# A change to a kernel

A Trainium2 kernel in Tile for eight cores. Each change is traced through the code before it is run; then its result is given, and at the end why.

## The inputs

From the reference program:

~~~python
D_MODEL = 1024
BATCH = 1
SEQ = 256
DEPTH = 1
HEAD_DIM = 64
N_HEADS_SWA = 8
N_KV_SWA = 2
GROUP_SWA = N_HEADS_SWA // N_KV_SWA
WINDOW = 128
N_HEADS_MOBA = 8
MOBA_BLOCK = 256
MOBA_TOPK = 3
MOBA_QCHUNK = 16
ROPE_THETA = 10000.0
N_EXPERTS = 32
TOP_K = 4
D_FF = D_MODEL
SWIGLU_LIMIT = 7.0
SWIGLU_ALPHA = 1.702
EXPERT_BLOCK = 256
LN_EPS = 1e-5
DEEPNORM_ALPHA = (2 * DEPTH) ** 0.25
DEEPNORM_BETA = (8 * DEPTH) ** -0.25
W_Q_SWA = N_HEADS_SWA * HEAD_DIM
W_KV_SWA = N_KV_SWA * HEAD_DIM
W_MOBA = N_HEADS_MOBA * HEAD_DIM
MIX_WIDTH = W_Q_SWA + W_MOBA
IN_WIDTH = W_Q_SWA + 2 * W_KV_SWA + 3 * W_MOBA
SPLITS = (W_Q_SWA, W_Q_SWA + W_KV_SWA, W_Q_SWA + 2 * W_KV_SWA,
          W_Q_SWA + 2 * W_KV_SWA + W_MOBA, W_Q_SWA + 2 * W_KV_SWA + 2 * W_MOBA)
kernel_name = 'hymba_style_swa_sink_moba_moe_deepnorm'
_drawn_inputs = setup_float32
def setup_float32(seed: int = 0) -> dict:
    key = jax.random.key(0)
    ks = jax.random.split(key, 16)
    f32 = jnp.float32
    def nrm(k, shape, scale):
        return scale * jax.random.normal(k, shape, f32)
    x = jax.random.normal(ks[0], (BATCH, SEQ, D_MODEL), f32)
    col_scale = jnp.concatenate([
        jnp.ones((W_Q_SWA + W_KV_SWA,), f32), jnp.full((W_KV_SWA,), DEEPNORM_BETA, f32),
        jnp.ones((2 * W_MOBA,), f32), jnp.full((W_MOBA,), DEEPNORM_BETA, f32)])
    w_in = nrm(ks[1], (DEPTH, D_MODEL, IN_WIDTH), D_MODEL ** -0.5) * col_scale
    b_in = nrm(ks[2], (DEPTH, IN_WIDTH), 0.02)
    sinks = nrm(ks[3], (DEPTH, N_HEADS_SWA), 1.0)
    w_out = nrm(ks[4], (DEPTH, MIX_WIDTH, D_MODEL), MIX_WIDTH ** -0.5 * DEEPNORM_BETA)
    b_out = nrm(ks[5], (DEPTH, D_MODEL), 0.02)
    ln1_g = 1.0 + nrm(ks[6], (DEPTH, D_MODEL), 0.02)
    ln1_b = nrm(ks[7], (DEPTH, D_MODEL), 0.02)
    w_router = nrm(ks[8], (DEPTH, D_MODEL, N_EXPERTS), D_MODEL ** -0.5)
    b_router = nrm(ks[9], (DEPTH, N_EXPERTS), 0.01)
    w1 = nrm(ks[10], (DEPTH, N_EXPERTS, D_MODEL, 2 * D_FF), D_MODEL ** -0.5 * DEEPNORM_BETA)
    b1 = nrm(ks[11], (DEPTH, N_EXPERTS, 2 * D_FF), 0.02)
    w2 = nrm(ks[12], (DEPTH, N_EXPERTS, D_FF, D_MODEL), D_FF ** -0.5 * DEEPNORM_BETA)
    b2 = nrm(ks[13], (DEPTH, N_EXPERTS, D_MODEL), 0.02)
    ln2_g = 1.0 + nrm(ks[14], (DEPTH, D_MODEL), 0.02)
    ln2_b = nrm(ks[15], (DEPTH, D_MODEL), 0.02)
    return {'x': x, 'w_in': w_in, 'b_in': b_in, 'sinks': sinks, 'w_out': w_out, 'b_out': b_out,
            'ln1_g': ln1_g, 'ln1_b': ln1_b, 'w_router': w_router, 'b_router': b_router,
            'w1': w1, 'b1': b1, 'w2': w2, 'b2': b2, 'ln2_g': ln2_g, 'ln2_b': ln2_b}
def setup_float32(seed=0):
    import zlib
    import numpy as np
    out = dict(_drawn_inputs(seed))
    spreads = {}
    factors = {'b_in': 4.051,
     'sinks': 8.0,
     'b_out': 2.744,
     'b_router': 6.232,
     'b1': 8.0,
     'b2': 6.227,
     'ln2_g': 2.885,
     'ln2_b': 2.865}
    for name, (base, spread) in spreads.items():
        noise = np.random.default_rng([zlib.crc32(name.encode()), seed]).standard_normal(out[name].shape)
        drawn = base * np.exp(spread * noise) if base else spread * noise
        out[name] = __import__('jax').numpy.asarray(drawn.astype(out[name].dtype))
    for name, factor in factors.items():
        out[name] = (out[name] * factor).astype(out[name].dtype)
    return out
def setup_inputs():
    return {k: jnp.asarray(v).astype(jnp.bfloat16) for k, v in setup_float32(0).items()}
~~~

## The kernel

This version passes the check below.

~~~python
import numpy as np
from concourse import mybir
import concourse.bass as bass
F32 = mybir.dt.float32
BF = mybir.dt.bfloat16
I32 = mybir.dt.int32
AF = mybir.ActivationFunctionType
OP = mybir.AluOpType
AX = mybir.AxisListType
NEG = -1.0e30
ALPHA = 2.0 ** 0.25
EPS = 1e-5
C = 64
def input_shard_spec():
    ax = ("core_a", "core_b", "hbm")
    return {
        "w1": (None, ax, None, None),
        "w2": (None, ax, None, None),
        "b1": (None, ax, None),
        "b2": (None, ax, None),
    }
def rope_tables():
    inv = 1.0 / (10000.0 ** (np.arange(0, 64, 2, dtype=np.float32) / 64.0))
    ang = np.arange(256, dtype=np.float32)[:, None] * inv[None, :].astype(np.float32)
    cos, sin = np.cos(ang).astype(np.float32), np.sin(ang).astype(np.float32)
    tab = np.concatenate([cos, -sin, sin], axis=1)
    return np.ascontiguousarray(tab.reshape(2, 128, 96).transpose(1, 0, 2))
def kernel(tc, ins, outs):
    nc = tc.nc
    pe, dve, act, pool, sp = nc.tensor, nc.vector, nc.scalar, nc.gpsimd, nc.sync
    x, w_in, b_in = ins["x"][0], ins["w_in"][0], ins["b_in"]
    w1, w2, b1, b2 = ins["w1"][0], ins["w2"][0], ins["b1"][0], ins["b2"][0]
    w_out = ins["w_out"][0]
    out = outs[0][0]
    SYNC = mybir.DependencyInfo(mybir.DependencyClass.Sync, mybir.DependencyReason.DATA)
    rope_d = nc.inline_tensor(rope_tables(), name="rope_tab")
    with (
        tc.sbuf_pool(name="cst", bufs=1) as cst,
        tc.sbuf_pool(name="wts", bufs=3) as wts,
        tc.psum_pool(name="pbig", bufs=3) as pbig,
        tc.psum_pool(name="psm", bufs=2) as psm,
    ):
        def big(name):
            return pbig.tile([128, 2, 512], F32, tag="big", name=name)
        def sm(shape, dt, name):
            return psm.tile(shape, dt, tag="sm", name=name)
        recvA = cst.tile([128, 4, 512], BF, name="recvA")
        hall = cst.tile([128, 2, 1024], BF, name="hall")
        gall = cst.tile([128, 2, 32], BF, name="gall")
        fin, recvY = hall, recvA
        with tc.collective(
            replica_groups=[list(range(8))],
            shared_outs=[recvA[:], hall[:], gall[:]],
            sems=8,
        ) as cc:
            s_rs1, s_h, s_g, s_y0, s_y1, s_y2, s_y3, s_fin = cc.sems
            att = tc.sbuf_pool(name="att", bufs=1)
            ap = att.__enter__()
            x_sb = ap.tile([128, 2, 1024], BF, name="x_sb")
            sp.dma_start(out=x_sb[:], in_=x.rearrange("(t p) d -> p t d", p=128))
            pid = nc.partition_id()
            g = pid // 4
            w_sb = ap.tile([128, 8, 6, 64], BF, name="w_sb")
            cols = [pid * 64, pid * 64 + 768, g * 64 + 512, pid * 64 + 1280, g * 64 + 640, pid * 64 + 1792]
            for s_ in range(6):
                (sp if s_ % 2 == 0 else act).dma_start(
                    out=w_sb[:, :, s_, :],
                    in_=w_in[:, bass.ds(cols[s_], 64)].rearrange("(k p) c -> p k c", p=128),
                )
            bfull = ap.tile([1, 2304], BF, name="bfull")
            act.dma_start(out=bfull[:], in_=b_in[:, :])
            rope = ap.tile([128, 2, 96], F32, name="rope")
            act.dma_start(out=rope[:], in_=rope_d[:, :, :])
            sink_b = ap.tile([128, 1], BF, name="sink_b")
            act.dma_start(out=sink_b[:], in_=ins["sinks"][0:1, bass.ds(pid, 1)].broadcast_to([128, 1]))
            wo = ap.tile([128, 1024], BF, name="wo")
            act.dma_start(out=wo[0:64, :], in_=w_out[bass.ds(pid * 64, 64), :])
            act.dma_start(out=wo[64:128, :], in_=w_out[bass.ds(pid * 64 + 512, 64), :])
            wd = []
            def wdma(out_ap, in_ap):
                d = sp.dma_start(out=out_ap, in_=in_ap)
                if len(wd) >= 3:
                    tc.add_manual_dep(d.ins, wd[-3].ins.name, SYNC, reason="throttle")
                wd.append(d)
            W1, W2 = [], []
            def w1_parts(e):
                a = wts.tile([128, 8, 2048], BF, tag="w1", name=f"w1_{e}")
                W1.append(a)
                return [(a[:, k, :], w1[e, k * 128:(k + 1) * 128, :]) for k in range(8)]
            def w2_parts(e, quarters, pool_, **kw):
                b = pool_.tile([128, 8, 1024], BF, name=f"w2_{e}", **kw)
                W2.append(b)
                v = w2[e].rearrange("(k p) f -> p k f", p=128)
                if not quarters:
                    return [(b[:, k:k + 2, :], v[:, k:k + 2, :]) for k in range(0, 8, 2)]
                ps = [(b[:, :, q * 256:(q + 1) * 256], v[:, :, q * 256:(q + 1) * 256]) for q in range(3)]
                return ps + [(b[:, k:k + 4, 768:1024], v[:, k:k + 4, 768:1024]) for k in (0, 4)]
            def load(parts):
                for o_, i_ in parts:
                    wdma(o_, i_)
            first = w1_parts(0)
            load(first[0:3])
            xo = ap.tile([32, 1024], BF, name="xo")
            sp.dma_start(out=xo[:], in_=x[bass.ds(pid * 32, 32), :])
            names = ("b_out", "ln1_g", "ln1_b", "ln2_g", "ln2_b")
            vec4 = ap.tile([4, 5, 256], BF, name="vec4")
            for n_, nm_ in enumerate(names):
                sp.dma_start(out=vec4[:, n_, :], in_=ins[nm_].rearrange("o (c j) -> (o c) j", c=4))
            wr_b = ap.tile([128, 8, 32], BF, name="wr_b")
            sp.dma_start(out=wr_b[:], in_=ins["w_router"][0].rearrange("(c p) e -> p c e", p=128))
            br_b = ap.tile([1, 32], BF, name="br_b")
            sp.dma_start(out=br_b[:], in_=ins["b_router"][:, :])
            b1_sb = cst.tile([8, 4, 256], BF, name="b1_sb")
            sp.dma_start(out=b1_sb[:], in_=b1.rearrange("e (f m) -> f e m", f=8))
            b2_sb = cst.tile([4, 1024], BF, name="b2_sb")
            sp.dma_start(out=b2_sb[:], in_=b2[:, :])
            load(first[3:])
            load(w2_parts(0, False, wts, tag="w2", bufs=2))
            load(w1_parts(1))
            load(w2_parts(1, False, wts, tag="w2", bufs=2))
            load(w1_parts(2))
            D = ap.tile([128, 128], F32, name="Dpw")
            pool.iota(D[:], pattern=[[-1, 128]], base=0, channel_multiplier=1, allow_small_or_imprecise_dtypes=True)
            ident = cst.tile([128, 128], BF, name="ident")
            dve.tensor_scalar(out=ident[:], in0=D[:], scalar1=0.0, scalar2=None, op0=OP.is_equal)
            ones = cst.tile([128, 128], BF, name="ones")
            dve.memset(ones[:], 1.0)
            mask = ap.tile([128, 2, 384], BF, name="mask")
            pool.memset(mask[:], 0.0)
            pool.affine_select(out=mask[:, :, 0:128], in_=mask[:, :, 0:128], pattern=[[0, 2], [-1, 128]], compare_op=OP.is_ge, fill=NEG, base=0, channel_multiplier=1)
            pool.affine_select(out=mask[:, :, 128:384], in_=mask[:, :, 128:384], pattern=[[0, 2], [-1, 256]], compare_op=OP.is_ge, fill=NEG, base=128, channel_multiplier=1)
            pool.affine_select(out=mask[:, 0, 128:384], in_=mask[:, 0, 128:384], pattern=[[1, 256]], compare_op=OP.is_gt, fill=NEG, base=0, channel_multiplier=-1)
            bin_sb = ap.tile([1, 6, 64], BF, name="bin_sb")
            for s_ in range(6):
                pool.tensor_copy(bin_sb[:, s_, :], bfull[:, bass.ds(cols[s_], 64)])
            xT = ap.tile([128, 8, 256], BF, name="xT")
            for t in range(2):
                pt = sm([128, 8, 128], BF, f"xTp{t}")
                for k in range(8):
                    pe.transpose(pt[:, k, :], x_sb[:, t, k * 128:(k + 1) * 128], ident[:])
                if t == 0:
                    dve.tensor_copy(xT[:, :, 0:128], pt[:])
                else:
                    act.copy(xT[:, :, 128:256], pt[:])
            qk = ap.tile([128, 2, 4, 64], BF, name="qk")
            v = ap.tile([128, 2, 128], BF, name="v")
            qkT = ap.tile([128, 2, 2, 128], BF, name="qkT")
            pj = big("proj")
            for t in range(2):
                for k in range(8):
                    pe.matmul(pj[:, t, 0:384], lhsT=xT[:, k, t * 128:(t + 1) * 128], rhs=w_sb[:, k].rearrange("p s c -> p (s c)"), start=(k == 0), stop=False)
                pe.matmul(pj[:, t, 0:384], lhsT=ones[0:1, 0:128], rhs=bin_sb[:].rearrange("o s c -> o (s c)"), start=False, stop=True)
                A = ap.tile([128, 8, 32], F32, name=f"ropeA{t}")
                B = ap.tile([128, 4, 2, 32], F32, name=f"ropeB{t}")
                dve.tensor_tensor(
                    out=A[:], in0=pj[:, t, 0:256].rearrange("p (h c) -> p h c", c=32),
                    in1=rope[:, t, 0:32].unsqueeze(1).broadcast_to([128, 8, 32]), op=OP.mult)
                sw = pj[:, t, 0:256].rearrange("p (h s c) -> p h s c", s=2, c=32)
                for s in range(2):
                    dve.tensor_tensor(
                        out=B[:, :, s, :], in0=sw[:, :, 1 - s, :],
                        in1=rope[:, t, 32 + 32 * s:64 + 32 * s].unsqueeze(1).broadcast_to([128, 4, 32]), op=OP.mult)
                dve.tensor_tensor(out=qk[:, t].rearrange("p h c -> p (h c)"), in0=A[:].rearrange("p h c -> p (h c)"),
                                  in1=B[:].rearrange("p h s c -> p (h s c)"), op=OP.add)
                act.copy(v[:, t, :], pj[:, t, 256:384])
                pt = sm([128, 2, 128], BF, f"qkTp{t}")
                for s in range(2):
                    pe.transpose(pt[:, s, :], qk[:, t, 2 * s:2 * s + 2, :].rearrange("p h c -> p (h c)"), ident[:])
                act.copy(qkT[:, t], pt[:])
            sink = ap.tile([128, 1], F32, name="sink")
            nsink = ap.tile([128, 1], F32, name="nsink")
            dve.tensor_copy(sink[:], sink_b[:])
            dve.tensor_scalar(out=nsink[:], in0=sink_b[:], scalar1=-1.0, scalar2=None, op0=OP.mult)
            p_sb = ap.tile([128, 2, 384], BF, name="p_sb")
            pT = ap.tile([128, 6, 128], BF, name="pT")
            oTp = [None, None]
            rng = [slice(0, 128), slice(128, 384)]
            scs = []
            for h in range(2):
                hp = slice(64 * h, 64 * h + 64)
                sc = big(f"scores{h}")
                scs.append(sc)
                for t in range(2):
                    w = 128 * (t + 1)
                    pe.matmul(sc[:, t, 0:w], lhsT=ident[:], rhs=mask[:, h, rng[t]], start=True, stop=False)
                    pe.matmul(sc[:, t, 0:w], lhsT=qkT[hp, t, 0, :], rhs=qkT[hp, 0:t + 1, 1, :], start=False, stop=True)
            for h in range(2):
                sc = scs[h]
                mx = ap.tile([128, 2], F32, name=f"mx{h}")
                for t in range(2):
                    dve.tensor_reduce(out=mx[:, t:t + 1], in_=sc[:, t, 0:128 * (t + 1)], axis=AX.X, op=OP.max)
                nm = ap.tile([128, 2], F32, name=f"nm{h}")
                if h == 0:
                    dve.tensor_scalar(out=nm[:], in0=mx[:], scalar1=-0.125, scalar2=nsink[:], op0=OP.mult, op1=OP.min)
                else:
                    dve.tensor_scalar(out=nm[:], in0=mx[:], scalar1=-0.125, scalar2=None, op0=OP.mult)
                den = ap.tile([128, 2], F32, name=f"den{h}")
                for t in range(2):
                    act.activation(p_sb[:, h, rng[t]], sc[:, t, 0:128 * (t + 1)], AF.Exp, bias=nm[:, t:t + 1], scale=0.125, accum_out=den[:, t:t + 1])
                if h == 0:
                    es = ap.tile([128, 2], F32, name="es")
                    act.activation(es[:], nm[:], AF.Exp, bias=sink[:])
                    dve.tensor_tensor(out=den[:], in0=den[:], in1=es[:], op=OP.add)
                rd = ap.tile([128, 2], F32, name=f"rd{h}")
                dve.reciprocal(rd[:], den[:])
                for t in range(2):
                    dve.tensor_scalar(out=p_sb[:, h, rng[t]], in0=p_sb[:, h, rng[t]], scalar1=rd[:, t:t + 1], scalar2=None, op0=OP.mult)
                ptp = sm([128, 3, 128], BF, f"pTp{h}")
                for j in range(3):
                    pe.transpose(ptp[:, j, :], p_sb[:, h, j * 128:(j + 1) * 128], ident[:])
                (dve.tensor_copy if h == 0 else act.copy)(pT[:, 3 * h:3 * h + 3], ptp[:])
            oTp = sm([128, 256], F32, "oTp")
            for h in range(2):
                op_ = slice(64 * h, 64 * h + 64)
                pe.matmul(oTp[op_, 0:128], lhsT=v[:, 0, op_], rhs=pT[:, 3 * h, :], start=True, stop=True)
                pe.matmul(oTp[op_, 128:256], lhsT=v[:, 0, op_], rhs=pT[:, 3 * h + 1, :], start=True, stop=False)
                pe.matmul(oTp[op_, 128:256], lhsT=v[:, 1, op_], rhs=pT[:, 3 * h + 2, :], start=False, stop=True)
            oT = ap.tile([128, 256], BF, name="oT")
            dve.tensor_copy(oT[:], oTp[:])
            mixs = ap.tile([128, 2, 1024], BF, name="mixs")
            for t in range(2):
                mp = big(f"mix{t}")
                for n in range(2):
                    pe.matmul(mp[:, n, :], lhsT=oT[:, t:256:2], rhs=wo[:, n * 512:(n + 1) * 512], start=True, stop=True)
                dve.tensor_copy(mixs[:, t, 0:512], mp[:, 0, :])
                act.copy(mixs[:, t, 512:1024], mp[:, 1, :])
            rA = recvA[:].rearrange("p a b -> p (a b)").rearrange("p (t d) -> p t d", t=2)
            inc = cc.remote_dma_broadcast_einops(rA, mixs[:], remote_sem=s_rs1, rearrange="R (S i) t d -> S (R i) t d", sizes={"S": 8})
            cc.wait_inc(s_rs1, inc, acquire=[recvA[:]])
            identf = cst.tile([128, 128], F32, name="identf")
            U = cst.tile([128, 128], BF, name="U")
            dve.tensor_scalar(out=identf[:], in0=D[:], scalar1=0.0, scalar2=None, op0=OP.is_equal)
            dve.tensor_scalar(out=U[:], in0=D[:], scalar1=0.0, scalar2=None, op0=OP.is_lt)
            epsr = cst.tile([1, 2], F32, name="epsr")
            dve.memset(epsr[:, 0:1], 0.0)
            dve.memset(epsr[:, 1:2], EPS)
            onesf = cst.tile([1, 128], F32, name="onesf")
            dve.memset(onesf[:], 1.0)
            Dm = ap.tile([128, 136], I32, name="Dm")
            pool.iota(Dm[:], pattern=[[-1, 136]], base=1031, channel_multiplier=8)
            selb = cst.tile([128, 136], BF, name="selb")
            dve.tensor_scalar(out=Dm[:], in0=Dm[:], scalar1=127, scalar2=None, op0=OP.bitwise_and)
            dve.tensor_scalar(out=selb[:], in0=Dm[:], scalar1=0.0, scalar2=None, op0=OP.is_equal)
            def sel(q):
                return selb[:, 7 - q:135 - q]
            Dx = ap.tile([32, 131], F32, name="Dx")
            pool.iota(Dx[:], pattern=[[-1, 131]], base=3, channel_multiplier=4, allow_small_or_imprecise_dtypes=True)
            selx = ap.tile([32, 131], BF, name="selx")
            dve.tensor_scalar(out=selx[:], in0=Dx[:], scalar1=0.0, scalar2=None, op0=OP.is_equal)
            Dq = ap.tile([4, 32, 4], F32, name="Dq")
            pool.iota(Dq[:], pattern=[[0, 32], [1, 4]], base=0, channel_multiplier=-1, allow_small_or_imprecise_dtypes=True)
            Q4 = ap.tile([4, 128], BF, name="Q4")
            dve.tensor_scalar(out=Q4[:], in0=Dq[:].rearrange("k a b -> k (a b)"), scalar1=0.0, scalar2=None, op0=OP.is_equal)
            Dg = ap.tile([128, 32, 4], F32, name="Dg")
            pool.iota(Dg[:], pattern=[[-4, 32], [0, 4]], base=0, channel_multiplier=1, allow_small_or_imprecise_dtypes=True)
            G4 = cst.tile([128, 128], F32, name="G4")
            Dgf = Dg[:].rearrange("p a b -> p (a b)")
            dve.tensor_scalar(out=G4[:], in0=Dgf, scalar1=0.0, scalar2=0.25, op0=OP.is_ge, op1=OP.mult)
            dve.scalar_tensor_tensor(out=G4[:], in0=Dgf, scalar=3.0, in1=G4[:], op0=OP.is_le, op1=OP.mult)
            wr = ap.tile([128, 8, 32], F32, name="wr")
            pool.tensor_copy(wr[:], wr_b[:])
            br = ap.tile([1, 32], F32, name="br")
            tie = ap.tile([1, 32], F32, name="tie")
            pool.iota(tie[:], pattern=[[1, 32]], base=0, channel_multiplier=0, allow_small_or_imprecise_dtypes=True)
            dve.scalar_tensor_tensor(out=br[:], in0=tie[:], scalar=-1.0e-7, in1=br_b[:], op0=OP.mult, op1=OP.add)
            iotaC = cst.tile([128, C], F32, name="iotaC")
            pool.iota(iotaC[:], pattern=[[1, C]], base=0, channel_multiplier=0, allow_small_or_imprecise_dtypes=True)
            De = ap.tile([8, 8, C], F32, name="De")
            pool.iota(De[:], pattern=[[-1, 8], [0, C]], base=0, channel_multiplier=1, allow_small_or_imprecise_dtypes=True)
            E8 = cst.tile([8, 8, C], BF, name="E8")
            pool.tensor_scalar(out=E8[:], in0=De[:], scalar1=0.0, scalar2=None, op0=OP.is_equal)
            xop = sm([128, 256], F32, "xop")
            for c in range(4):
                pe.matmul(xop[:], lhsT=selx[:, 3 - c:131 - c], rhs=xo[:, c * 256:(c + 1) * 256], start=(c == 0), stop=(c == 3))
            xr = ap.tile([128, 256], F32, name="xr")
            dve.tensor_scalar(out=xr[:], in0=xop[:], scalar1=ALPHA, scalar2=None, op0=OP.mult)
            vecs = {}
            for n_ in range(1, 5):
                vp = sm([128, 256], F32, f"vp{n_}")
                pe.matmul(vp[:], lhsT=Q4[:], rhs=vec4[:, n_, :], start=True, stop=True)
                vt = cst.tile([128, 256], F32, name="v_" + names[n_])
                act.copy(vt[:], vp[:])
                vecs[names[n_]] = vt
            def ln_prep(pfx):
                st = sm([128, 2], F32, pfx + "sp")
                pe.matmul(st[:], lhsT=onesf[:], rhs=epsr[:], start=True, stop=False)
                return st
            def layer_norm(zp, st, gname, pool_, pfx):
                st6 = pool_.tile([128, 6], F32, name=pfx + "st6")
                dve.bn_stats(out=st6[:], in_=zp)
                mv = pool_.tile([128, 2], F32, name=pfx + "mv")
                dve.bn_aggr(out=mv[:], in_=st6[:])
                dve.scalar_tensor_tensor(out=mv[:, 1:2], in0=mv[:, 0:1], scalar=mv[:, 0:1], in1=mv[:, 1:2], op0=OP.mult, op1=OP.add)
                pe.matmul(st[:], lhsT=G4[:], rhs=mv[:], start=False, stop=True)
                ms = pool_.tile([128, 2], F32, name=pfx + "ms")
                dve.tensor_copy(ms[:], st[:])
                m2 = pool_.tile([128, 1], F32, name=pfx + "m2")
                dve.tensor_scalar(out=m2[:], in0=ms[:, 0:1], scalar1=ms[:, 0:1], scalar2=ms[:, 1:2], op0=OP.mult, op1=OP.min)
                sd = pool_.tile([128, 1], F32, name=pfx + "sd")
                act.activation(sd[:], m2[:], AF.Sqrt, scale=-1.0, bias=ms[:, 1:2])
                tt = pool_.tile([128, 256], F32, name=pfx + "tt")
                dve.scalar_tensor_tensor(out=tt[:], in0=zp, scalar=ms[:, 0:1], in1=vecs[gname][:], op0=OP.subtract, op1=OP.mult)
                rstd = pool_.tile([128, 1], F32, name=pfx + "rstd")
                dve.reciprocal(rstd[:], sd[:])
                return tt, rstd
            st1 = ln_prep("l1")
            zp = sm([128, 256], F32, "z1p")
            pe.matmul(zp[:], lhsT=Q4[:], rhs=vec4[:, 0, :], start=True, stop=False)
            pe.matmul(zp[:], lhsT=identf[:], rhs=xr[:], start=False, stop=False)
            for t in range(2):
                for c in range(4):
                    q = t * 4 + c
                    pe.matmul(zp[:], lhsT=sel(q), rhs=rA[:, t, c * 256:(c + 1) * 256], start=False, stop=(q == 7))
            tt, rstd = layer_norm(zp[:], st1, "ln1_g", ap, "l1")
            hb = cst.tile([128, 256], BF, name="hb")
            dve.scalar_tensor_tensor(out=hb[:], in0=tt[:], scalar=rstd[:], in1=vecs["ln1_b"][:], op0=OP.mult, op1=OP.add)
            inc = cc.remote_dma_broadcast_einops(hall[:].rearrange("p t d -> p (t d)"), hb[:], remote_sem=s_h, repeat="R (i q) j -> S (R i) (q j)", sizes={"q": 8})
            cc.wait_inc(s_h, inc, acquire=[hall[:]])
            h32 = cst.tile([128, 256], F32, name="h32")
            dve.scalar_tensor_tensor(out=h32[:], in0=tt[:], scalar=rstd[:], in1=vecs["ln1_b"][:], op0=OP.mult, op1=OP.add)
            lg = sm([32, 32], F32, "lg")
            pe.matmul(lg[:], lhsT=onesf[:, 0:32], rhs=br[:], start=True, stop=False)
            hTp = big("hTp")
            hT = ap.tile([128, 2, 128], F32, name="hT")
            for k in range(2):
                pe.transpose(hTp[:, k, 0:128], h32[:, k * 128:(k + 1) * 128], identf[:])
            dve.tensor_copy(hT[:, 0, :], hTp[:, 0, 0:128])
            act.copy(hT[:, 1, :], hTp[:, 1, 0:128])
            for k in range(2):
                for c in range(4):
                    pe.matmul(lg[:], lhsT=hT[:, k, c:128:4], rhs=wr[:, c * 2 + k, :], start=False, stop=(c == 3 and k == 1))
            l_sb = ap.tile([32, 32], F32, name="l_sb")
            dve.tensor_copy(l_sb[:], lg[:])
            top8 = ap.tile([32, 8], F32, name="top8")
            dve.max(top8[:], l_sb[:])
            nmx = ap.tile([32, 1], F32, name="nmx")
            dve.tensor_scalar(out=nmx[:], in0=top8[:, 0:1], scalar1=-1.0, scalar2=None, op0=OP.mult)
            el = ap.tile([32, 32], F32, name="el")
            act.activation(el[:], l_sb[:], AF.Exp, bias=nmx[:])
            gs = ap.tile([32, 1], F32, name="gs")
            em = ap.tile([32, 32], F32, name="em")
            dve.scalar_tensor_tensor(out=em[:], in0=l_sb[:], scalar=top8[:, 3:4], in1=el[:], op0=OP.is_ge, op1=OP.mult, accum_out=gs[:])
            dve.reciprocal(gs[:], gs[:])
            gb = ap.tile([32, 32], BF, name="gb")
            dve.tensor_scalar(out=gb[:], in0=em[:], scalar1=gs[:], scalar2=None, op0=OP.mult)
            inc = cc.remote_dma_broadcast_einops(gall[:].rearrange("p t e -> p (t e)"), gb[:], remote_sem=s_g, repeat="R (i t) e -> S (R i) (t e)", sizes={"t": 2})
            cc.wait_inc(s_g, inc, acquire=[gall[:]])
            hr = cst.tile([128, 256], F32, name="hr")
            pool.tensor_scalar(out=hr[:], in0=h32[:], scalar1=ALPHA, scalar2=None, op0=OP.mult)
            att.__exit__(None, None, None)
            moe = tc.sbuf_pool(name="moe", bufs=1)
            mp_ = moe.__enter__()
            load(w2_parts(2, False, mp_))
            gl = mp_.tile([128, 2, 4], F32, name="gl")
            dve.tensor_copy(gl[:], gall[:, :, bass.ds(pid * 4, 4)])
            mk = mp_.tile([128, 2, 4], BF, name="mk")
            dve.tensor_scalar(out=mk[:], in0=gl[:], scalar1=0.0, scalar2=None, op0=OP.is_gt)
            posp = sm([128, 2, 4], F32, "posp")
            pe.matmul(posp[:, 0, :], lhsT=U[:], rhs=mk[:, 0, :], start=True, stop=True)
            pe.matmul(posp[:, 1, :], lhsT=U[:], rhs=mk[:, 1, :], start=True, stop=False)
            pe.matmul(posp[:, 1, :], lhsT=ones[:], rhs=mk[:, 0, :], start=False, stop=True)
            pos = mp_.tile([128, 2, 4], F32, name="pos")
            dve.tensor_copy(pos[:], posp[:])
            P = mp_.tile([128, 2, 4, C], BF, name="P")
            PG = mp_.tile([128, 2, 4, C], BF, name="PG")
            for t in range(2):
                for e in range(4):
                    dve.tensor_scalar(out=PG[:, t, e, :], in0=iotaC[:], scalar1=pos[:, t, e:e + 1], scalar2=gl[:, t, e:e + 1], op0=OP.is_equal, op1=OP.mult)
                dve.tensor_scalar(out=P[:, t], in0=PG[:, t], scalar1=0.0, scalar2=None, op0=OP.is_gt)
            xg = mp_.tile([128, 8, 4 * C], BF, name="xg")
            for kk in range(0, 8, 4):
                gp = big(f"gp{kk}")
                flat = gp[:].rearrange("p a b -> p (a b)")
                for k4 in range(4):
                    k = kk + k4
                    for t in range(2):
                        pe.matmul(flat[:, k4 * 256:(k4 + 1) * 256], lhsT=hall[:, t, k * 128:(k + 1) * 128], rhs=P[:, t].rearrange("p e c -> p (e c)"), start=(t == 0), stop=(t == 1))
                dve.tensor_copy(xg[:, kk:kk + 2, :].rearrange("p k c -> p (k c)"), flat[:, 0:512])
                act.copy(xg[:, kk + 2:kk + 4, :].rearrange("p k c -> p (k c)"), flat[:, 512:1024])
            load(w1_parts(3))
            load(w2_parts(3, True, wts, tag="w2", bufs=2))
            actT = [None] * 4
            def stage1(e):
                gl_ = big(f"GL{e}")
                for s in range(2):
                    pe.matmul(gl_[:, s, :], lhsT=b1_sb[:, e, s:256:2], rhs=E8[:].rearrange("p f c -> p (f c)"), start=True, stop=False, skip_group_check=True)
                for k in range(8):
                    for f in range(8):
                        for s in range(2):
                            pe.matmul(gl_[:, s, f * C:(f + 1) * C], lhsT=W1[e][:, k, 256 * f + s:256 * (f + 1):2], rhs=xg[:, k, e * C:(e + 1) * C],
                                      start=False, stop=(k == 7), skip_group_check=True)
                gt = mp_.tile([128, 512], F32, name=f"gt{e}", tag="gt")
                dve.tensor_scalar(out=gt[:], in0=gl_[:, 0, :], scalar1=7.0, scalar2=None, op0=OP.min)
                sg = mp_.tile([128, 512], F32, name=f"sg{e}", tag="sg")
                act.activation(sg[:], gt[:], AF.Sigmoid, scale=1.702)
                ln = mp_.tile([128, 512], F32, name=f"ln{e}", tag="ln")
                dve.tensor_scalar(out=ln[:], in0=gl_[:, 1, :], scalar1=7.0, scalar2=-7.0, op0=OP.min, op1=OP.max)
                dve.scalar_tensor_tensor(out=ln[:], in0=ln[:], scalar=1.0, in1=gt[:], op0=OP.add, op1=OP.mult)
                a_ = mp_.tile([128, 8, C], BF, name=f"actT{e}", tag="actT", bufs=4)
                dve.tensor_tensor(out=a_[:].rearrange("p f c -> p (f c)"), in0=ln[:], in1=sg[:], op=OP.mult)
                actT[e] = a_
            Ysb = [mp_.tile([128, 1024], BF, name=f"Y{pr}") for pr in range(2)]
            def stage2(pr, yp, cols):
                w = cols.stop - cols.start
                for f in range(8):
                    for s in range(2):
                        e = 2 * pr + s
                        pe.matmul(yp[s * C:(s + 1) * C, 0:w], lhsT=actT[e][:, f, :], rhs=W2[e][:, f, cols], start=(f == 0), stop=(f == 7), skip_group_check=True)
            stage1(0)
            PGT = mp_.tile([128, 2, 2, 128], BF, name="PGT")
            tp = sm([128, 2, 2, 128], BF, "PGTp")
            for pr in range(2):
                for t in range(2):
                    pe.transpose(tp[:, pr, t, :], PG[:, t, 2 * pr:2 * pr + 2, :].rearrange("p e c -> p (e c)"), ident[:])
            act.copy(PGT[:], tp[:])
            glb = mp_.tile([128, 2, 4], BF, name="glb")
            pool.tensor_copy(glb[:], gl[:])
            glT = mp_.tile([4, 2, 128], BF, name="glT")
            tp2 = sm([4, 2, 128], BF, "glTp")
            for t in range(2):
                pe.transpose(tp2[:, t, :], glb[:, t, :], ident[:])
            act.copy(glT[:], tp2[:])
            stage1(1)
            stage1(2)
            yp = big("Yp01")
            for n in range(2):
                ns = slice(n * 512, (n + 1) * 512)
                stage2(0, yp[:, n, :], ns)
                (dve.tensor_copy if n == 0 else act.copy)(Ysb[0][:, ns], yp[:, n, :])
            stage1(3)
            st2 = ln_prep("l2")
            z2p = sm([128, 256], F32, "z2p")
            pe.matmul(z2p[:], lhsT=identf[:], rhs=hr[:], start=True, stop=False)
            rY = recvY[:]
            s_y = [s_y0, s_y1, s_y2, s_y3]
            for q in range(4):
                qs = slice(q * 256, (q + 1) * 256)
                yq = big(f"yq{q}")
                for t in range(2):
                    pe.matmul(yq[:, t, 0:256], lhsT=glT[:, t, :], rhs=b2_sb[:, qs], start=True, stop=False)
                    pe.matmul(yq[:, t, 0:256], lhsT=PGT[:, 0, t, :], rhs=Ysb[0][:, qs], start=False, stop=False)
                yp = big(f"Yp23_{q}")
                stage2(1, yp[:, 0, :], qs)
                dve.tensor_copy(Ysb[1][:, qs], yp[:, 0, 0:256])
                for t in range(2):
                    pe.matmul(yq[:, t, 0:256], lhsT=PGT[:, 1, t, :], rhs=Ysb[1][:, qs], start=False, stop=True)
                ys = mp_.tile([128, 2, 256], BF, name=f"ys{q}", tag="ys", bufs=2)
                dve.tensor_copy(ys[:, 0, :], yq[:, 0, 0:256])
                act.copy(ys[:, 1, :], yq[:, 1, 0:256])
                rq = rY[:, q, :].rearrange("p (t j) -> p t j", t=2)
                inc = cc.remote_dma_broadcast_einops(rq, ys[:], remote_sem=s_y[q], rearrange="R (S i) t j -> S (R i) t j", sizes={"S": 8})
                cc.wait_inc(s_y[q], inc, acquire=[rY[:, q, :]])
                for t in range(2):
                    pe.matmul(z2p[:], lhsT=sel(t * 4 + q), rhs=rq[:, t, :], start=False, stop=(q == 3 and t == 1))
            tt, rstd = layer_norm(z2p[:], st2, "ln2_g", mp_, "l2")
            ob = mp_.tile([128, 256], BF, name="ob")
            dve.scalar_tensor_tensor(out=ob[:], in0=tt[:], scalar=rstd[:], in1=vecs["ln2_b"][:], op0=OP.mult, op1=OP.add)
            inc = cc.remote_dma_broadcast_einops(fin[:].rearrange("p t d -> p (t d)"), ob[:], remote_sem=s_fin, repeat="R (i q) j -> S (R i) (q j)", sizes={"q": 8})
            cc.wait_inc(s_fin, inc, acquire=[fin[:]])
        sp.dma_start(out=out.rearrange("(p t) d -> p t d", t=2), in_=fin[:])
        moe.__exit__(None, None, None)
~~~

## The check

Each version is built for the chip and then run in the instruction-level simulator with its race detector on. The run must end, and the outputs must be finite and agree with the reference within bounds. A version can fail by a data race, a semaphore race, a deadlock, NaN or inf, wrong values, a read of memory that it has not written, or a refusal by the build. The simulator fills memory that was never written with NaN and refuses most reads of bytes that still belong to an earlier tile. Tile gives a tile its slot at its first write; tiles of one tag take their slots in the order in which the code first writes them, while other ready work may be reordered; a deadlock over slots is found when the kernel is built.

## Change 1, to the kernel above

~~~diff
--- before.py
+++ after.py
@@ -51,9 +51,9 @@
         with tc.collective(
             replica_groups=[list(range(8))],
             shared_outs=[recvA[:], hall[:], gall[:]],
-            sems=8,
+            sems=6,
         ) as cc:
-            s_rs1, s_h, s_g, s_y0, s_y1, s_y2, s_y3, s_fin = cc.sems
+            s_rs1, s_h, s_g, s_y0, s_y1, s_fin = cc.sems
             att = tc.sbuf_pool(name="att", bufs=1)
             ap = att.__enter__()
             x_sb = ap.tile([128, 2, 1024], BF, name="x_sb")
@@ -99,22 +99,21 @@
                 for o_, i_ in parts:
                     wdma(o_, i_)
             first = w1_parts(0)
-            load(first[0:3])
+            names = ("b_out", "ln1_g", "ln1_b", "ln2_g", "ln2_b")
             xo = ap.tile([32, 1024], BF, name="xo")
-            sp.dma_start(out=xo[:], in_=x[bass.ds(pid * 32, 32), :])
-            names = ("b_out", "ln1_g", "ln1_b", "ln2_g", "ln2_b")
             vec4 = ap.tile([4, 5, 256], BF, name="vec4")
-            for n_, nm_ in enumerate(names):
-                sp.dma_start(out=vec4[:, n_, :], in_=ins[nm_].rearrange("o (c j) -> (o c) j", c=4))
             wr_b = ap.tile([128, 8, 32], BF, name="wr_b")
-            sp.dma_start(out=wr_b[:], in_=ins["w_router"][0].rearrange("(c p) e -> p c e", p=128))
             br_b = ap.tile([1, 32], BF, name="br_b")
-            sp.dma_start(out=br_b[:], in_=ins["b_router"][:, :])
             b1_sb = cst.tile([8, 4, 256], BF, name="b1_sb")
-            sp.dma_start(out=b1_sb[:], in_=b1.rearrange("e (f m) -> f e m", f=8))
             b2_sb = cst.tile([4, 1024], BF, name="b2_sb")
-            sp.dma_start(out=b2_sb[:], in_=b2[:, :])
-            load(first[3:])
+            small = [(xo[:], x[bass.ds(pid * 32, 32), :]), (wr_b[:], ins["w_router"][0].rearrange("(c p) e -> p c e", p=128))]
+            small += [(vec4[:, n_, :], ins[nm_].rearrange("o (c j) -> (o c) j", c=4)) for n_, nm_ in enumerate(names)]
+            small += [(br_b[:], ins["b_router"][:, :]), (b1_sb[:], b1.rearrange("e (f m) -> f e m", f=8)), (b2_sb[:], b2[:, :])]
+            load(first[0:2])
+            for n_ in range(6):
+                for o_, i_ in small[2 * n_:2 * n_ + 2]:
+                    sp.dma_start(out=o_, in_=i_)
+                load(first[2 + n_:3 + n_])
             load(w2_parts(0, False, wts, tag="w2", bufs=2))
             load(w1_parts(1))
             load(w2_parts(1, False, wts, tag="w2", bufs=2))
@@ -291,9 +290,9 @@
                 mv = pool_.tile([128, 2], F32, name=pfx + "mv")
                 dve.bn_aggr(out=mv[:], in_=st6[:])
                 dve.scalar_tensor_tensor(out=mv[:, 1:2], in0=mv[:, 0:1], scalar=mv[:, 0:1], in1=mv[:, 1:2], op0=OP.mult, op1=OP.add)
-                pe.matmul(st[:], lhsT=G4[:], rhs=mv[:], start=False, stop=True)
+                pe.matmul(st, lhsT=G4[:], rhs=mv[:], start=False, stop=True)
                 ms = pool_.tile([128, 2], F32, name=pfx + "ms")
-                dve.tensor_copy(ms[:], st[:])
+                dve.tensor_copy(ms[:], st)
                 m2 = pool_.tile([128, 1], F32, name=pfx + "m2")
                 dve.tensor_scalar(out=m2[:], in0=ms[:, 0:1], scalar1=ms[:, 0:1], scalar2=ms[:, 1:2], op0=OP.mult, op1=OP.min)
                 sd = pool_.tile([128, 1], F32, name=pfx + "sd")
@@ -311,7 +310,7 @@
                 for c in range(4):
                     q = t * 4 + c
                     pe.matmul(zp[:], lhsT=sel(q), rhs=rA[:, t, c * 256:(c + 1) * 256], start=False, stop=(q == 7))
-            tt, rstd = layer_norm(zp[:], st1, "ln1_g", ap, "l1")
+            tt, rstd = layer_norm(zp[:], st1[:], "ln1_g", ap, "l1")
             hb = cst.tile([128, 256], BF, name="hb")
             dve.scalar_tensor_tensor(out=hb[:], in0=tt[:], scalar=rstd[:], in1=vecs["ln1_b"][:], op0=OP.mult, op1=OP.add)
             inc = cc.remote_dma_broadcast_einops(hall[:].rearrange("p t d -> p (t d)"), hb[:], remote_sem=s_h, repeat="R (i q) j -> S (R i) (q j)", sizes={"q": 8})
@@ -355,11 +354,13 @@
             dve.tensor_copy(gl[:], gall[:, :, bass.ds(pid * 4, 4)])
             mk = mp_.tile([128, 2, 4], BF, name="mk")
             dve.tensor_scalar(out=mk[:], in0=gl[:], scalar1=0.0, scalar2=None, op0=OP.is_gt)
-            posp = sm([128, 2, 4], F32, "posp")
+            posp = sm([128, 3, 4], F32, "posp")
             pe.matmul(posp[:, 0, :], lhsT=U[:], rhs=mk[:, 0, :], start=True, stop=True)
             pe.matmul(posp[:, 1, :], lhsT=U[:], rhs=mk[:, 1, :], start=True, stop=False)
             pe.matmul(posp[:, 1, :], lhsT=ones[:], rhs=mk[:, 0, :], start=False, stop=True)
-            pos = mp_.tile([128, 2, 4], F32, name="pos")
+            pe.matmul(posp[:, 2, :], lhsT=ones[:], rhs=mk[:, 0, :], start=True, stop=False)
+            pe.matmul(posp[:, 2, :], lhsT=ones[:], rhs=mk[:, 1, :], start=False, stop=True)
+            pos = mp_.tile([128, 3, 4], F32, name="pos")
             dve.tensor_copy(pos[:], posp[:])
             P = mp_.tile([128, 2, 4, C], BF, name="P")
             PG = mp_.tile([128, 2, 4, C], BF, name="PG")
@@ -377,41 +378,47 @@
                         pe.matmul(flat[:, k4 * 256:(k4 + 1) * 256], lhsT=hall[:, t, k * 128:(k + 1) * 128], rhs=P[:, t].rearrange("p e c -> p (e c)"), start=(t == 0), stop=(t == 1))
                 dve.tensor_copy(xg[:, kk:kk + 2, :].rearrange("p k c -> p (k c)"), flat[:, 0:512])
                 act.copy(xg[:, kk + 2:kk + 4, :].rearrange("p k c -> p (k c)"), flat[:, 512:1024])
+            big("skip")
             load(w1_parts(3))
             load(w2_parts(3, True, wts, tag="w2", bufs=2))
-            actT = [None] * 4
-            def stage1(e):
-                gl_ = big(f"GL{e}")
+            def stage1(e, gl_, w1t, xe):
                 for s in range(2):
                     pe.matmul(gl_[:, s, :], lhsT=b1_sb[:, e, s:256:2], rhs=E8[:].rearrange("p f c -> p (f c)"), start=True, stop=False, skip_group_check=True)
                 for k in range(8):
                     for f in range(8):
                         for s in range(2):
-                            pe.matmul(gl_[:, s, f * C:(f + 1) * C], lhsT=W1[e][:, k, 256 * f + s:256 * (f + 1):2], rhs=xg[:, k, e * C:(e + 1) * C],
+                            pe.matmul(gl_[:, s, f * C:(f + 1) * C], lhsT=w1t[:, k, 256 * f + s:256 * (f + 1):2], rhs=xe(k),
                                       start=False, stop=(k == 7), skip_group_check=True)
-                gt = mp_.tile([128, 512], F32, name=f"gt{e}", tag="gt")
+                gt = mp_.tile([128, 512], F32, name="gt", tag="gt")
                 dve.tensor_scalar(out=gt[:], in0=gl_[:, 0, :], scalar1=7.0, scalar2=None, op0=OP.min)
-                sg = mp_.tile([128, 512], F32, name=f"sg{e}", tag="sg")
+                sg = mp_.tile([128, 512], F32, name="sg", tag="sg")
                 act.activation(sg[:], gt[:], AF.Sigmoid, scale=1.702)
-                ln = mp_.tile([128, 512], F32, name=f"ln{e}", tag="ln")
+                ln = mp_.tile([128, 512], F32, name="ln", tag="ln")
                 dve.tensor_scalar(out=ln[:], in0=gl_[:, 1, :], scalar1=7.0, scalar2=-7.0, op0=OP.min, op1=OP.max)
                 dve.scalar_tensor_tensor(out=ln[:], in0=ln[:], scalar=1.0, in1=gt[:], op0=OP.add, op1=OP.mult)
-                a_ = mp_.tile([128, 8, C], BF, name=f"actT{e}", tag="actT", bufs=4)
+                a_ = mp_.tile([128, 8, C], BF, name="actT", tag="actT", bufs=4)
                 dve.tensor_tensor(out=a_[:].rearrange("p f c -> p (f c)"), in0=ln[:], in1=sg[:], op=OP.mult)
-                actT[e] = a_
-            Ysb = [mp_.tile([128, 1024], BF, name=f"Y{pr}") for pr in range(2)]
-            def stage2(pr, yp, cols):
+                return a_
+            def xe_of(e):
+                return lambda k: xg[:, k, e * C:(e + 1) * C]
+            def stage2(yp, jobs, cols):
                 w = cols.stop - cols.start
-                for f in range(8):
+                n_ = len(jobs[0])
+                for i in range(n_):
                     for s in range(2):
-                        e = 2 * pr + s
-                        pe.matmul(yp[s * C:(s + 1) * C, 0:w], lhsT=actT[e][:, f, :], rhs=W2[e][:, f, cols], start=(f == 0), stop=(f == 7), skip_group_check=True)
-            stage1(0)
-            PGT = mp_.tile([128, 2, 2, 128], BF, name="PGT")
-            tp = sm([128, 2, 2, 128], BF, "PGTp")
-            for pr in range(2):
-                for t in range(2):
-                    pe.transpose(tp[:, pr, t, :], PG[:, t, 2 * pr:2 * pr + 2, :].rearrange("p e c -> p (e c)"), ident[:])
+                        a_, w_, f = jobs[s][i]
+                        pe.matmul(yp[s * C:(s + 1) * C, 0:w], lhsT=a_[:, f, :], rhs=w_[:, f, cols], start=(i == 0), stop=(i == n_ - 1), skip_group_check=True)
+            def pair(a0, u0, a1, u1):
+                return [[(a0, u0, f) for f in range(8)], [(a1, u1, f) for f in range(8)]]
+            def single(a_, u):
+                return [[(a_, u, f) for f in range(s, 8, 2)] for s in range(2)]
+            a0 = stage1(0, big("GL0"), W1[0], xe_of(0))
+            PGT = mp_.tile([128, 3, 2, 128], BF, name="PGT")
+            tp = sm([128, 3, 2, 128], BF, "PGTp")
+            for t in range(2):
+                pe.transpose(tp[:, 0, t, :], PG[:, t, 0:2, :].rearrange("p e c -> p (e c)"), ident[:])
+                for s in range(2):
+                    pe.transpose(tp[:, 1 + s, t, :], PG[:, t, 2 + s:3 + s, :].broadcast_to([128, 2, C]), ident[:])
             act.copy(PGT[:], tp[:])
             glb = mp_.tile([128, 2, 4], BF, name="glb")
             pool.tensor_copy(glb[:], gl[:])
@@ -420,39 +427,56 @@
             for t in range(2):
                 pe.transpose(tp2[:, t, :], glb[:, t, :], ident[:])
             act.copy(glT[:], tp2[:])
-            stage1(1)
-            stage1(2)
-            yp = big("Yp01")
-            for n in range(2):
-                ns = slice(n * 512, (n + 1) * 512)
-                stage2(0, yp[:, n, :], ns)
-                (dve.tensor_copy if n == 0 else act.copy)(Ysb[0][:, ns], yp[:, n, :])
-            stage1(3)
-            st2 = ln_prep("l2")
-            z2p = sm([128, 256], F32, "z2p")
-            pe.matmul(z2p[:], lhsT=identf[:], rhs=hr[:], start=True, stop=False)
-            rY = recvY[:]
-            s_y = [s_y0, s_y1, s_y2, s_y3]
+            a1 = stage1(1, big("GL1"), W1[1], xe_of(1))
+            a2 = stage1(2, big("GL2"), W1[2], xe_of(2))
+            yT = [big(f"yT{t}") for t in range(2)]
+            bigC = big("bigC")
+            Ysb = mp_.tile([128, 3, 1024], BF, name="Ysb")
+            def bias():
+                for n in range(2):
+                    for t in range(2):
+                        pe.matmul(yT[t][:, n, :], lhsT=glT[:, t, :], rhs=b2_sb[:, n * 512:(n + 1) * 512], start=True, stop=False, skip_group_check=True)
+            def scatter(y, pg, cols, stop=False):
+                for t in range(2):
+                    pe.matmul(yT[t][:].rearrange("p a b -> p (a b)")[:, cols], lhsT=pg(t), rhs=y[:, cols], start=False, stop=stop, skip_group_check=True)
+            halves = [slice(0, 512), slice(512, 1024)]
+            for g_, jobs in enumerate((pair(a0, W2[0], a1, W2[1]), single(a2, W2[2]))):
+                for n in range(2):
+                    yp = sm([128, 512], F32, f"Yp{g_}{n}")
+                    stage2(yp, jobs, halves[n])
+                    (dve.tensor_copy if n == 0 else act.copy)(Ysb[:, g_, halves[n]], yp[:])
+            bias()
+            for g_ in range(2):
+                for n in range(2):
+                    scatter(Ysb[:, g_], lambda t: PGT[:, g_, t, :], halves[n])
+            a3 = stage1(3, bigC, W1[3], xe_of(3))
+            z2p, st2 = bigC[:, 0, 0:256], bigC[:, 1, 0:2]
+            pe.matmul(st2, lhsT=onesf[:], rhs=epsr[:], start=True, stop=False)
+            pe.matmul(z2p, lhsT=identf[:], rhs=hr[:], start=True, stop=False)
+            ysA = mp_.tile([128, 3, 2, 256], BF, name="ysA")
+            ysB = mp_.tile([128, 1, 2, 256], BF, name="ysB")
+            job3 = single(a3, W2[3])
+            def receive(q, last):
+                for t in range(2):
+                    pe.matmul(z2p, lhsT=sel(t * 4 + q), rhs=recvY[:, q, t * 256:(t + 1) * 256], start=False, stop=(last and t == 1))
             for q in range(4):
                 qs = slice(q * 256, (q + 1) * 256)
-                yq = big(f"yq{q}")
-                for t in range(2):
-                    pe.matmul(yq[:, t, 0:256], lhsT=glT[:, t, :], rhs=b2_sb[:, qs], start=True, stop=False)
-                    pe.matmul(yq[:, t, 0:256], lhsT=PGT[:, 0, t, :], rhs=Ysb[0][:, qs], start=False, stop=False)
-                yp = big(f"Yp23_{q}")
-                stage2(1, yp[:, 0, :], qs)
-                dve.tensor_copy(Ysb[1][:, qs], yp[:, 0, 0:256])
-                for t in range(2):
-                    pe.matmul(yq[:, t, 0:256], lhsT=PGT[:, 1, t, :], rhs=Ysb[1][:, qs], start=False, stop=True)
-                ys = mp_.tile([128, 2, 256], BF, name=f"ys{q}", tag="ys", bufs=2)
-                dve.tensor_copy(ys[:, 0, :], yq[:, 0, 0:256])
-                act.copy(ys[:, 1, :], yq[:, 1, 0:256])
-                rq = rY[:, q, :].rearrange("p (t j) -> p t j", t=2)
-                inc = cc.remote_dma_broadcast_einops(rq, ys[:], remote_sem=s_y[q], rearrange="R (S i) t j -> S (R i) t j", sizes={"S": 8})
-                cc.wait_inc(s_y[q], inc, acquire=[rY[:, q, :]])
-                for t in range(2):
-                    pe.matmul(z2p[:], lhsT=sel(t * 4 + q), rhs=rq[:, t, :], start=False, stop=(q == 3 and t == 1))
-            tt, rstd = layer_norm(z2p[:], st2, "ln2_g", mp_, "l2")
+                yp = sm([128, 256], F32, f"Yp3_{q}")
+                stage2(yp, job3, qs)
+                dve.tensor_copy(Ysb[:, 2, qs], yp[:])
+                scatter(Ysb[:, 2], lambda t: PGT[:, 2, t, :], qs, stop=(q == 3))
+                ys = ysA[:, q] if q < 3 else ysB[:, 0]
+                for t in range(2):
+                    (act.copy if t == 1 else dve.tensor_copy)(ys[:, t, :], yT[t][:].rearrange("p a b -> p (a b)")[:, qs])
+                if q == 2:
+                    inc = cc.remote_dma_broadcast_einops(recvY[:, 0:3, :].rearrange("p q f -> p (q f)"), ysA[:].rearrange("p q t j -> p (q t j)"), remote_sem=s_y0, rearrange="R (S i) f -> S (R i) f", sizes={"S": 8})
+                    cc.wait_inc(s_y0, inc, acquire=[recvY[:, 0:3, :]])
+            inc = cc.remote_dma_broadcast_einops(recvY[:, 3, :], ysB[:].rearrange("p q t j -> p (q t j)"), remote_sem=s_y1, rearrange="R (S i) f -> S (R i) f", sizes={"S": 8})
+            for q in range(3):
+                receive(q, False)
+            cc.wait_inc(s_y1, inc, acquire=[recvY[:, 3, :]])
+            receive(3, True)
+            tt, rstd = layer_norm(z2p, st2, "ln2_g", mp_, "l2")
             ob = mp_.tile([128, 256], BF, name="ob")
             dve.scalar_tensor_tensor(out=ob[:], in0=tt[:], scalar=rstd[:], in1=vecs["ln2_b"][:], op0=OP.mult, op1=OP.add)
             inc = cc.remote_dma_broadcast_einops(fin[:].rearrange("p t d -> p (t d)"), ob[:], remote_sem=s_fin, repeat="R (i q) j -> S (R i) (q j)", sizes={"q": 8})
~~~

### Trace

1. The diff in order.
   - Semaphores go from 8 to 6; `s_y2` and `s_y3` are gone.
   - Small input loads are gathered in `small` and interleaved with the pieces of `first`.
   - `layer_norm` takes `st` as an access pattern.
   - `posp`/`pos` grow to [128,3,4].
   - `big("skip")` is added and never written.
   - `stage1` takes its PSUM tile, weights and slicer as arguments; `gt`, `sg`, `ln`, `actT` get constant names.
   - `stage2` takes job lists: `pair` for experts 0/1, `single` for 2 and for 3.
   - `PGT`/`tp` become [128,3,2,128], with a broadcast transpose input.
   - `yT0`, `yT1`, `bigC` hold the tag `big`; `Yp*` move to tag `sm`; `z2p` and `st2` become parts of `bigC`.
   - Four exchanges become two, from `ysA` (3 quarters) and `ysB` (1).

2. Loads. `small` has 2+5+3 = 10 entries. For `n_`=0 it issues `small[0:2]` then `first[2:3]`; for `n_`=4, `small[8:10]` then `first[6:7]`; for `n_`=5, an empty slice then `first[7:8]`. With `load(first[0:2])`, all eight pieces and all ten small tensors go out once. `vec4[:, n_, :]` still follows `names`, so `vec4[:, 0, :]` is `b_out`. The throttle chain `wd[-3]` sees the same sequence. Closed.

3. `posp`. Three groups share one bank: 3*4*4 = 48 bytes. Column group 0 is finished before group 1's `start=True`, and group 1 before group 2's. As the Trainium skill's PSUM page states, a first matmul clears bits over the bank and not data, so the finished values stay. Group 2 is started, then accumulated. The whole tile is written before `dve.tensor_copy(pos[:], posp[:])`. `pos[:, 2, :]` has no reader, which is harmless.

4. Slots of tag `big`: 3 slots of 4 KiB, two banks each; `psm` has the other two banks. First writes come in the order gp0, gp4, GL0, GL1, GL2, yT0, yT1, bigC. Can the three long-lived tiles starve something? yT0 needs GL0's slot, freed after the reads into `gt` and `ln`; yT1 needs GL1's, bigC needs GL2's. No `big` tile is first written after bigC, so nothing waits on yT0, yT1 or bigC. `big("skip")` has no write, so it never takes a slot.

5. Slots of tag `sm`: `posp`, `tp`, `tp2`, `Yp00`, `Yp01`, `Yp10`, `Yp11`, `Yp3_0..3`, two slots. `tp` is 3*2*128*2 = 1536 bytes, `Yp` 512*4 = 2048 bytes; each fits a bank. Each is drained by a copy that depends only on its own matmuls. `st2` and `z2p` used to hold both slots here and no longer do, so `Yp3_q` has room.

6. Weight slots. W1[3] takes W1[0]'s slot after GL0's matmuls. W2[3] takes W2[0]'s after the `pair` jobs, which need a0, a1, W2[0], W2[1] only. None waits for W2[3]. W2[2] is in `mp_`. No cycle.

7. `single(a2, W2[2])`. Row half s=0 receives f = 0,2,4,6, and s=1 receives f = 1,3,5,7, four matmuls each, `start` at i=0 and `stop` at i=3. The halves are partitions 0-63 and 64-127, so different quadrants; a start in one does not clear the other. The two partial sums of one expert must then be added. `PGT[:, 1, t, :]` is the transpose of `PG[:, t, 2:3, :]` repeated twice, so rows 0-63 and 64-127 both hold expert 2's gates, and the scatter's contraction over 128 rows adds the halves. For s=1 the index is expert 3, used with `Ysb[:, 2]`. `PGT[:, 0]` is experts 0 and 1, matching `pair`. Correct.

8. Is the broadcast transpose operand legal? It is [128,2,64] with a step of 0 in the middle dim: partition from dim 0, later dims plain element steps, 128 columns in all. The output is [128,128] bf16 with unit step, aligned, like its neighbours. `qkT[hp, 0:t + 1, 1, :]` shows a three-dim operand on TensorE, though as the moving one. The printed lines do not show whether the builder takes the unflattened shape in `transpose`; nothing printed refuses it. A residual risk.

9. yT accumulation. `bias()` starts each of four banks once over all 512 columns. Later scatters use `start=False`: g_=0 and 1 by halves, then quarters. Every column gets bias + experts 0/1 + 2 + 3. No further `start` hits those banks. At q=0 the copy reads columns 0-255 of bank 0 while the group is unstopped; the skill allows a synchronised read of a partial sum mid-group, and these matmuls carry `skip_group_check=True`. Scatter q=1 writes the same bank as the read of q=0: it is the same tile, so Tile orders the two engines. Closed.

10. `bigC`. GL3 fills both banks, then DVE reads bank 0 into `gt` and bank 1 into `ln`. `st2` starts in bank 1, `z2p` in bank 0. Could their starts destroy GL3 data before the reads? Both are slices of one tile, so a write-after-read dependency holds them. Separate banks keep the two groups from clearing each other. `z2p` gets `hr`, then q=0,1,2 (two matmuls each), then q=3 with `stop` at t=1: eight selections, as before. `st2` gets EPS, then `G4` in `layer_norm`, also as before.

11. Exchange layout. `ysA` flattened as (q t j) is 3*512 = 1536 columns, matching `recvY[:, 0:3, :]` flattened as (q f). `receive` reads `t * 256:(t + 1) * 256` of row q, so (t j) agrees. The partition split 8*16 is the earlier one. `ysB` goes to `recvY[:, 3, :]`. `ysA[:, q]` is written for q=0..2 before the send at q==2; `ysB[:, 0]` at q=3.

12. Semaphores. `s_y0` and `s_y1` each carry one broadcast and one wait. Each core sends y0 before waiting on it, and no send of y0 needs another core's y1, so no cycle. May a fast core overwrite `recvA` while a slow one reads `rA`? A core reaches y0 only after `s_g` from all cores, and each sends `gb` only after its `zp` matmuls over `rA`. For `fin` = `hall`, `ob` needs `s_y0` and `s_y1` from all cores, whose payloads depend on their gathers from `hall`. Ordered.

13. Space. Growth is Ysb +2048, ysA/ysB 4096 against 2048, PGT +512, pos +16: about 4.6 KiB. `wts` is 131072 bytes, `cst` about 23000, `mp_` about 47000: near 201000 of about 212,800. Fits with over 11 KiB spare while `mp_` is open.

14. Rounding: experts 2 and 3 are now stored as two bf16 halves, an error of the same order as one bf16 value. Reused names `gt` and `actT` have explicit tags; a rewrite of `gt` waits for the previous readers, and `actT` has four buffers for four results.

15. Weighing. No race, clearing or starvation was found. The riskiest new accesses are the broadcast transpose (step 8) and the reuse of `bigC`, the latter closed by the dependency within one tile. The forecast is a pass, with some chance of a build refusal over the transpose operand or the unwritten tile.

Verdict before the run: it passes the check (chance of passing: 80 in 100).

### Result

The version was refused by the build.

~~~text
AssertionError: matmul: the stationary operand (lhsT) lowers to [[512, 128], [0, 2], [1, 64]], which must be a [K, M] pattern with exactly one free dimension (got 3 dims including the partition dim); slice or rearrange lhsT so its free dims merge (the compiler back end: "RHS AP can only have one free dimension")
~~~

## Trying a fix

The build refuses a stationary operand that lowers to `[[512, 128], [0, 2], [1, 64]]`. `PG` holds 2*4*64 = 512 elements per partition, so the 512 is its row step over 128 partitions; the step of 0 with count 2 is `broadcast_to([128, 2, C])`, and the 64 is C. That is `PG[:, t, 2 + s:3 + s, :].broadcast_to([128, 2, C])`, added by the change as the transposed input. `transpose` takes its data as lhsT, which may have one free dimension. A repeat of step 0 cannot merge with a step of 1, so `rearrange` alone would not help. Step 8 left this open and compared it with a moving operand. A repair that keeps one transpose for each expert and `t` has to supply 128 contiguous columns holding each expert's gates twice. Storing both copies in SBUF keeps the output layout of `tp` and `PGT`.

~~~diff
--- before.py
+++ after.py
@@ -415,9 +415,13 @@
             a0 = stage1(0, big("GL0"), W1[0], xe_of(0))
             PGT = mp_.tile([128, 3, 2, 128], BF, name="PGT")
+            PGD = mp_.tile([128, 2, 2, 2, C], BF, name="PGD")
+            for t in range(2):
+                for r in range(2):
+                    dve.tensor_copy(PGD[:, t, :, r, :], PG[:, t, 2:4, :])
             tp = sm([128, 3, 2, 128], BF, "PGTp")
             for t in range(2):
                 pe.transpose(tp[:, 0, t, :], PG[:, t, 0:2, :].rearrange("p e c -> p (e c)"), ident[:])
                 for s in range(2):
-                    pe.transpose(tp[:, 1 + s, t, :], PG[:, t, 2 + s:3 + s, :].broadcast_to([128, 2, C]), ident[:])
+                    pe.transpose(tp[:, 1 + s, t, :], PGD[:, t, s, :, :].rearrange("p r c -> p (r c)"), ident[:])
             act.copy(PGT[:], tp[:])
             glb = mp_.tile([128, 2, 4], BF, name="glb")
~~~

`PGD[:, t, s]` is two runs of 64 adjacent elements, which merge into one free dimension of 128 with step 1, as in the neighbouring transpose of experts 0 and 1. Rows 0-63 and 64-127 of `PGT` still repeat the expert's gates. The new tile takes 1024 bytes per partition of the roughly 11 KiB spare. What remains is a fault hidden behind this early refusal, such as the unwritten `big("skip")` or the reuse of `bigC`. Chance of passing: 84 in 100.

The patched version passed the check.

The run confirms that the build accepts the materialised operand and that the values agree with the reference; the patched version was not run on a chip. The four copies were not tried apart from the transpose edit. The patch cures the fault: the doubled gates still reach both row halves of `PGT`. It costs four VectorE copies and 1024 bytes per partition. The unwritten `big("skip")` and the reuse of `bigC` brought no failure. The sentence before the patch that a repair "has to supply 128 contiguous columns" is stricter than the message: it asks for one free dimension, and a single constant step meets it too, as in `oT[:, t:256:2]`.

## Why change 1 failed

The rule that decides is the builder's, given by its message: the data of a TensorE transpose is the stationary operand of a matmul, and that operand must lower to exactly one free dimension. Two adjacent free dims such as these, with counts 2 and 64, merge only when the outer step equals the inner step times the inner count. Here the inner step times the inner count is 64 and the outer step is 0, so two free dims remain. Before the change every expert pair was read as `PG[:, t, 2 * pr:2 * pr + 2, :]`, whose expert step of 64 met that condition and was flattened by `rearrange`.

On a chip. The build refuses this version, so no program exists and nothing reaches a chip.

The trace in hindsight. Step 8 went wrong. It had the right operand and the right question, then leaned to acceptance: "partition from dim 0, later dims plain element steps" and "nothing printed refuses it". Its evidence was `qkT[hp, 0:t + 1, 1, :]`, which it itself called "the moving one"; a moving operand says nothing about `lhsT`.

The printed code pointed the other way. Every other `lhsT` and transpose input is one run or one stride, such as `oT[:, t:256:2]` and `hT[:, k, c:128:4]`. The transpose two lines above in the same hunk flattens explicitly with `.rearrange("p e c -> p (e c)")`.

Step 13's "about 4.6 KiB" is slightly off, since its own terms add to 4624 bytes, or 4.5 KiB; nothing turned on it. Step 15 rightly named this operand among the riskiest accesses, yet ranked a pass above a refusal. The passing run of the patched version showed no failure from the unwritten tile that step 15 also listed as a risk.

To carry over. When a change gives a TensorE transpose or `lhsT` a broadcast or multi-dim input, write out its [step, count] pairs and check that the free dims merge into one; a multi-dim `rhs` elsewhere is no precedent.
